# A change to a kernel

A Trainium2 kernel in Tile for eight cores. Each change is traced through the code before it is run; then its result is given, and at the end why.

## The inputs

From the reference program:

~~~python
D_MODEL = 1024
BATCH = 1
SEQ = 1024
DEPTH = 1
CHUNK = 64
CONV_WIDTH = D_MODEL
CONV_GROUPS = 16
CONV_K = 3
LRU_WIDTH = D_MODEL
LRU_HEADS = 16
LRU_HEAD_DIM = LRU_WIDTH // LRU_HEADS
LRU_CONV_K = 4
LRU_C = 8.0
D_FF = ((-(-8 * D_MODEL // 3)) + 255) // 256 * 256
RMS_EPS = 1e-6
IN_WIDTHS = (CONV_WIDTH, CONV_WIDTH, CONV_WIDTH, LRU_WIDTH, LRU_WIDTH, D_MODEL, D_MODEL)
IN_TOTAL = sum(IN_WIDTHS)
SPLIT_POINTS = tuple(int(v) for v in np.cumsum(IN_WIDTHS)[:-1])
kernel_name = "hybrid_shortconv_rglru_gated_merge"
_drawn_inputs = setup_float32
def setup_float32(seed: int = 0) -> dict:
    key = jax.random.key(0)
    ks = jax.random.split(key, 24)
    f32 = jnp.float32
    nrm = lambda k, shape, fan_in: jax.random.normal(k, shape, f32) * (fan_in ** -0.5)
    x = jax.random.normal(ks[0], (BATCH, SEQ, D_MODEL), f32)
    ln1_g = 1.0 + 0.02 * jax.random.normal(ks[1], (DEPTH, D_MODEL), f32)
    w_in = nrm(ks[2], (DEPTH, D_MODEL, IN_TOTAL), D_MODEL)
    conv_a_w = nrm(ks[3], (DEPTH, CONV_K, CONV_WIDTH), CONV_K)
    conv_b_w = nrm(ks[4], (DEPTH, LRU_CONV_K, LRU_WIDTH), LRU_CONV_K)
    conv_b_b = 0.02 * jax.random.normal(ks[5], (DEPTH, LRU_WIDTH), f32)
    lru_wa = nrm(ks[6], (DEPTH, LRU_HEADS, LRU_HEAD_DIM, LRU_HEAD_DIM), LRU_HEAD_DIM)
    lru_ba = 0.02 * jax.random.normal(ks[7], (DEPTH, LRU_WIDTH), f32)
    lru_wx = nrm(ks[8], (DEPTH, LRU_HEADS, LRU_HEAD_DIM, LRU_HEAD_DIM), LRU_HEAD_DIM)
    lru_bx = 0.02 * jax.random.normal(ks[9], (DEPTH, LRU_WIDTH), f32)
    u = jax.random.uniform(ks[10], (DEPTH, LRU_WIDTH), f32, 0.9, 0.999)
    s = u ** (1.0 / LRU_C)
    lru_lambda = jnp.log(s) - jnp.log1p(-s)
    w_out_a = nrm(ks[11], (DEPTH, CONV_WIDTH, D_MODEL), CONV_WIDTH)
    w_out_b = nrm(ks[12], (DEPTH, LRU_WIDTH, D_MODEL), LRU_WIDTH)
    gate_bias = 0.02 * jax.random.normal(ks[13], (DEPTH, 2, D_MODEL), f32)
    w_o = nrm(ks[14], (DEPTH, D_MODEL, D_MODEL), D_MODEL)
    ln2_g = 1.0 + 0.02 * jax.random.normal(ks[15], (DEPTH, D_MODEL), f32)
    w_ffn_gate = nrm(ks[16], (DEPTH, D_MODEL, D_FF), D_MODEL)
    w_ffn_up = nrm(ks[17], (DEPTH, D_MODEL, D_FF), D_MODEL)
    w_ffn_down = nrm(ks[18], (DEPTH, D_FF, D_MODEL), D_FF)
    final_g = 1.0 + 0.02 * jax.random.normal(ks[19], (D_MODEL,), f32)
    return {"x": x, "ln1_g": ln1_g, "w_in": w_in, "conv_a_w": conv_a_w,
            "conv_b_w": conv_b_w, "conv_b_b": conv_b_b, "lru_wa": lru_wa,
            "lru_ba": lru_ba, "lru_wx": lru_wx, "lru_bx": lru_bx,
            "lru_lambda": lru_lambda, "w_out_a": w_out_a, "w_out_b": w_out_b,
            "gate_bias": gate_bias, "w_o": w_o, "ln2_g": ln2_g,
            "w_ffn_gate": w_ffn_gate, "w_ffn_up": w_ffn_up,
            "w_ffn_down": w_ffn_down, "final_g": final_g}
def setup_float32(seed=0):
    import zlib
    import numpy as np
    out = dict(_drawn_inputs(seed))
    spreads = {}
    factors = {'ln1_g': 2.743,
     'lru_ba': 59.662,
     'lru_bx': 54.703,
     'gate_bias': 8.0,
     'ln2_g': 12.072,
     'final_g': 8.047,
     'conv_b_b': 4.791}
    for name, (base, spread) in spreads.items():
        noise = np.random.default_rng([zlib.crc32(name.encode()), seed]).standard_normal(out[name].shape)
        drawn = base * np.exp(spread * noise) if base else spread * noise
        out[name] = __import__('jax').numpy.asarray(drawn.astype(out[name].dtype))
    for name, factor in factors.items():
        out[name] = (out[name] * factor).astype(out[name].dtype)
    return out
def setup_inputs():
    return {k: jnp.asarray(v).astype(jnp.bfloat16) for k, v in setup_float32(0).items()}
~~~

## The kernel

This version passes the check below. Lines that stand in the diff are not repeated here, as marked.

~~~python
from concourse import bass, mybir
from concourse.libnrt import (
    PhysicalAddress,
    get_dma_mask_from_physical,
    logical_to_physical_core_id,
)
from concourse.kernels.custom_comms.operand import DstId, remote_transfer
from concourse.masks import make_identity
BF = mybir.dt.bfloat16
F32 = mybir.dt.float32
ACTF = mybir.ActivationFunctionType
ALU = mybir.AluOpType
D = 1024
S = 1024
P = 128
KB = 8
DFF2 = 1408
JB = 11
EPS = 1e-6
# ... lines 20 to 25 stand in the diff
        "lru_wa": (None, MESH, None, None),
        "lru_ba": (None, MESH),
        "lru_wx": (None, MESH, None, None),
        "lru_bx": (None, MESH),
        "lru_lambda": (None, MESH),
        "gate_bias": (None, None, MESH),
        "w_ffn_gate": (None, None, "hbm"),
        "w_ffn_up": (None, None, "hbm"),
        "w_ffn_down": (None, "hbm", None),
    }
def _phys(arm, r):
    base = arm.logical - arm.logical % 8
    return logical_to_physical_core_id(base + r, arm.node_id_4, trn_type="TRN2")
def _split(mask, n, taken=0):
    free = [e for e in range(16) if (mask & ~taken) >> e & 1][:n]
    assert len(free) == n
    return sum(1 << e for e in free)
def kernel(tc, ins, outs):
    nc = tc.nc
    out = outs[0]
    V, A, G, T, SY = nc.vector, nc.scalar, nc.gpsimd, nc.tensor, nc.sync
    x = ins["x"][0]
    w_in = ins["w_in"][0]
    E = mybir.EngineType
    from contextlib import ExitStack
    with ExitStack() as es:
        pp = es.enter_context(tc.sbuf_pool(name="persist", bufs=1))
# ... lines 53 to 58 stand in the diff
        rh = pp.tile([P, 640], F32, name="rh")
        rp = pp.tile([P, D], BF, name="rp")
        fin = pp.tile([P, 8, D], BF, name="fin")
        yas = pp.tile([P, 8, P], BF, name="yas")
        ybs = pp.tile([P, 8, P], BF, name="ybs")
        gsend = pp.tile([P, 8, 2, P], BF, name="gsend")
        hsend = pp.tile([P, 640], F32, name="hsend")
        ident2 = pp.tile([P, P], BF, name="ident2")
# ... lines 67 to 73 stand in the diff
        ln1c = pp.tile([P, 8], F32, name="ln1c")
        mhalf = pp.tile([P, 4], F32, name="mhalf")
        xo = pp.tile([P, D], BF, name="xo")
        woa = pp.tile([P, KB, D], BF, name="woa")
        wob = pp.tile([P, KB, D], BF, name="wob")
        wo = pp.tile([P, KB, D], BF, name="wo")
        wg = pp.tile([P, KB, DFF2], BF, name="wg")
# ... lines 81 to 115 stand in the diff
            for nm, ap, n in items:
                r0 = at.setdefault("n", 0)
                eng.dma_start(out=prow[r0 : r0 + n, :], in_=ap)
                at[nm] = r0
                at["n"] = r0 + n
        params(
            G,
            (
                ("gb", ins["conv_b_w"][0], 4),
                ("bb", ins["conv_b_b"][:, :], 1),
# ... lines 126 to 132 stand in the diff
                    out=t[h * 64 : h * 64 + 64, h * 64 : h * 64 + 64],
                    in_=ins[nm][0, h],
# ... lines 135 to 141 stand in the diff
        def load(o, i):
            d = SY.dma_start(out=o, in_=i)
            if len(big) >= 2:
                tc.add_manual_dep(
                    d.ins,
                    big[-2].ins.name,
                    mybir.DependencyInfo(mybir.DependencyClass.Sync, mybir.DependencyReason.DATA),
# ... lines 149 to 160 stand in the diff
            for k in range(0, n, step):
                e = min(n, k + step)
                load(w[:, k:e], src[:, k:e])
        def cols(w, nm):
            src = ins[nm][0].rearrange("(k p) c -> p k c", p=P)
            for j in range(0, JB, 4):
                c = slice(j * P, min(j + 4, JB) * P)
                for k in range(0, KB, 4):
# ... lines 169 to 177 stand in the diff
                ("ba", ins["lru_ba"][:, :], 1),
                ("bx", ins["lru_bx"][:, :], 1),
                ("lam", ins["lru_lambda"][:, :], 1),
                ("gbias", ins["gate_bias"][0], 2),
# ... lines 182 to 269 stand in the diff
                T.matmul(z[i][:], wst[i][:], st[h]["ub"][:], start=True, stop=True)
        def lru_act(h):
            zr, zi = st[h]["z"]
            tr = q2.tile([P, 512], F32, name="tr", tag="u")
            ti = q2.tile([P, 512], BF, name="ti")
            av = st[h]["av"] = q2.tile([P, 512], F32, name="av")
            tv = st[h]["tv"] = q2.tile([P, 512], BF, name="tv")
            A.activation(tr[:], zr[:], ACTF.Tanh, bias=cst[:, 3:4], scale=0.5)
            A.activation(ti[:], zi[:], ACTF.Tanh, bias=cst[:, 4:5], scale=0.5)
            A.activation(tv[:], tr[:], ACTF.Tanh, bias=cst[:, 2:3], scale=cst[:, 2:3])
            A.activation(av[:], tr[:], ACTF.Exp, bias=cst[:, 1:2], scale=cst[:, 1:2])
            A.activation(tr[:], av[:], ACTF.Square)
            st[h]["sq"], st[h]["ti"] = tr, ti
        def lru_iu(h):
            ti = st[h]["ti"]
            iu = st[h]["iu"] = q2.tile([P, 512], BF, name="iu")
            G.tensor_scalar(ti[:], ti[:], 1.0, None, ALU.add)
# ... lines 287 to 335 stand in the diff
                ACTF.Tanh,
                bias=cst[:, 5 + i : 6 + i],
                scale=0.5,
            )
        def a2a(src, dst, sem):
            for arm in tc.SwitchCoreId([E.Pool], n=512):
                me = arm.logical % 8
                ph = arm.pa.phys
                masks = [get_dma_mask_from_physical(ph, _phys(arm, d)) for d in range(8)]
                order = sorted(range(8), key=lambda d: (bin(masks[d]).count("1"), d))
                trs, taken = [], 0
                for d in order:
                    em = _split(masks[d], 2, taken)
                    taken |= em
                    pa = PhysicalAddress.from_phys(_phys(arm, d))
                    trs.append(
                        remote_transfer(
# ... lines 353 to 463 stand in the diff
        a2a(lambda d: f(gsend[:, d]), lambda m: f(rg[:, m]), sg)
        cc.wait_inc(sg, 16, acquire=[rg[:]])
        p1.close()
        z = es.enter_context(tc.sbuf_pool(name="ph2", bufs=1, reuse_waits="tile"))
        z2 = es.enter_context(tc.sbuf_pool(name="ph2b", bufs=2, reuse_waits="tile"))
        wu = z.tile([P, KB, DFF2], BF, name="wu")
        wd = z.tile([P, JB, D], BF, name="wd")
        gf = z.tile([P, D], BF, name="gf")
        cols(wu, "w_ffn_up")
        chunks(wd, "w_ffn_down", 2)
        SY.dma_start(out=gf[:], in_=ins["final_g"][:].partition_broadcast(P))
        mg = z.tile([P, KB, P], BF, name="mg")
        pab = {}
        def out_proj(i, mh):
            b = pab[i, mh] = bank()
            w, y = ((woa, rya), (wob, ryb))[i]
            for m in range(4):
                mm = mh * 4 + m
                for k in range(KB):
                    T.matmul(
                        b[:, m * P : (m + 1) * P],
                        w[:, k, mm * P : (mm + 1) * P],
                        y[:, k],
                        start=(k == 0),
                        stop=(k == KB - 1),
                    )
        def merge(mh):
            ms = slice(mh * 4, mh * 4 + 4)
            t1 = z2.tile([P, 4, P], BF, name="t1")
            t2 = z2.tile([P, 4, P], BF, name="t2")
            for i, tt in enumerate((t1, t2)):
                V.scalar_tensor_tensor(
                    tt[:],
                    rg[:, ms, i],
                    1.0,
                    pab[i, mh][:].rearrange("p (m r) -> p m r", r=P),
                    ALU.add,
                    ALU.mult,
                )
            V.tensor_tensor(mg[:, ms], t1[:], t2[:], ALU.add)
        out_proj(0, 0)
        out_proj(0, 1)
        out_proj(1, 0)
        merge(0)
        out_proj(1, 1)
        merge(1)
        x1 = z.tile([P, KB, P], BF, name="x1")
        sq = z.tile([P, KB, P], BF, name="sq")
        hs_v = hsend[:, :512].bitcast(BF).rearrange("p (k r) -> p k r", r=P)
        wb = [bank(), bank()]
        def w_o_mm(mh, kh):
            for m in range(4):
                mm = mh * 4 + m
                for k in range(kh * 4, kh * 4 + 4):
                    T.matmul(
                        wb[mh][:, m * P : (m + 1) * P],
                        wo[:, k, mm * P : (mm + 1) * P],
                        mg[:, k],
                        start=False,
                        stop=(k == KB - 1),
                        skip_group_check=True,
                    )
        for mm in range(KB):
            T.matmul(
                wb[mm // 4][:, mm % 4 * P : (mm % 4 + 1) * P],
                xo[:, mm * P : (mm + 1) * P],
                ident2[:],
                start=(mm % 4 == 0),
                stop=False,
                skip_group_check=True,
            )
        w_o_mm(0, 0)
        w_o_mm(1, 0)
        w_o_mm(0, 1)
        w_o_mm(1, 1)
        bv = bank()
        for mh in range(2):
            ms = slice(mh * 4, mh * 4 + 4)
            wv = wb[mh][:].rearrange("p (m r) -> p m r", r=P)
            g2 = g2h[:, ms].unsqueeze(2).to_broadcast([P, 4, P])
            V.tensor_tensor(hs_v[:, ms], wv, g2, ALU.mult)
            A.activation(sq[:, ms], wv, ACTF.Square, scale=0.5)
        V.tensor_tensor(sq[:, :4], sq[:, :4], sq[:, 4:], ALU.add)
        V.tensor_tensor(sq[:, :2], sq[:, :2], sq[:, 2:4], ALU.add)
        for mh in range(2):
            A.activation(
                x1[:, mh * 4 : mh * 4 + 4], wb[mh][:].rearrange("p (m r) -> p m r", r=P), ACTF.Copy, scale=0.5
            )
        dmy2 = z.tile([P, 4], F32, name="dmy2")
        rs_own = hsend[:, 512:640]
        vv = z.tile([P, P], F32, name="vv")
        def ffn_rstd():
            for k in range(2):
                T.matmul(bv[:, :P], ones[:], sq[:, k], start=(k == 0), stop=(k == 1))
            V.tensor_scalar(vv[:], bv[:, :P], 1.0 / D, EPS, ALU.mult, ALU.add)
            A.activation(vv[:], vv[:], ACTF.Sqrt)
# ... lines 560 to 580 stand in the diff
            hid = z.tile([P, JB, P], BF, name=f"hid{nm}")
            for j0 in range(0, JB, 4):
                n = min(4, JB - j0)
                bg, bu = bank(), bank()
                for b, w in ((bg, wg), (bu, wu)):
                    first = j0 == 0 and w is wg and nm == "own"
                    for ks in ((0, 1, 2, 3), (4, 5, 6, 7)) if first else (range(KB),):
                        for j in range(n):
                            for k in ks:
                                T.matmul(
                                    b[:, j * P : (j + 1) * P],
                                    w[:, k, (j0 + j) * P : (j0 + j + 1) * P],
                                    hv[:, k],
                                    start=(j == 0 and k == 0) if first else (k == 0),
                                    stop=(k == KB - 1),
                                    skip_group_check=first,
                                )
                    if j0 == 0 and w is wg and nm == "own":
                        ffn_rstd()
                rb = rsv.unsqueeze(1).to_broadcast([P, n, P])
                gg = z2.tile([P, 4, P], F32, name="gg")
                gs = z2.tile([P, 4, P], BF, name="gs")
                uu = z2.tile([P, 4, P], BF, name="uu")
                v3 = lambda b: b[:, : n * P].rearrange("p (j r) -> p j r", r=P)
                V.tensor_tensor(gg[:, :n], v3(bg), rb, ALU.mult)
                A.activation(gs[:, :n], gg[:, :n], ACTF.Silu)
                V.tensor_tensor(uu[:, :n], v3(bu), rb, ALU.mult)
                V.tensor_tensor(hid[:, j0 : j0 + n], gs[:, :n], uu[:, :n], ALU.mult)
            return hid
        def down(hid, n, b, last):
            for k in range(JB):
                T.matmul(
                    b[:], hid[:, k], wd[:, k, n * 512 : n * 512 + 512], start=(k == 0), stop=(k == JB - 1 and not last)
                )
        hid_own = gate_up(hsend, "own")
        hid_peer = gate_up(rh, "peer")
        A.activation(dmy2[:], mhalf[:], ACTF.Sqrt, scale=-1.0)
        psend = z.tile([P, D], BF, name="psend")
        bs = [bank(), bank()]
        down(hid_peer, 0, bs[0], False)
        V.tensor_copy(psend[:, :512], bs[0][:])
        down(hid_peer, 1, bs[1], False)
        V.tensor_copy(psend[:, 512:], bs[1][:])
        pair(psend[:], rp[:], spp)
        cc.wait_inc(spp, 16, acquire=[rp[:]])
        cuts = (0, 512, 896, 1024)
        fs = z.tile([P, 8], F32, name="fs")
        xg = z.tile([P, 896], F32, name="xg")
        jk = z.tile([P, D], BF, name="jk")
        fsend = z.tile([P, D], BF, name="fsend")
        for n in range(3):
            c0, c1 = cuts[n], cuts[n + 1]
            ns = slice(c0, c1)
            b = bank()
            bv_ = b[:, : c1 - c0]
            for m in range(c0 // P, c1 // P):
                T.matmul(
                    b[:, m * P - c0 : (m + 1) * P - c0],
                    x1[:, m],
                    ident[:],
                    start=(m == c0 // P),
                    stop=False,
                    skip_group_check=True,
                )
            for k in range(JB):
                T.matmul(
                    bv_, hid_own[:, k], wd[:, k, ns], start=False, stop=(n < 2 and k == JB - 1), skip_group_check=True
                )
            if n < 2:
                V.tensor_tensor(xg[:, ns], bv_, rp[:, ns], ALU.add)
                A.activation(jk[:, ns], xg[:, ns], ACTF.Square, accum_out=fs[:, n : n + 1])
            else:
                T.matmul(bv_, ident[:], rp[:, ns], start=False, stop=True, skip_group_check=True)
                A.activation(jk[:, ns], bv_, ACTF.Square, accum_out=fs[:, n : n + 1])
            if n == 0:
                V.tensor_scalar(fs[:, 4:5], fs[:, 0:1], D * EPS, 1.0 / D, ALU.add, ALU.mult)
            if n == 1:
                V.scalar_tensor_tensor(fs[:, 5:6], fs[:, 1:2], 1.0 / D, fs[:, 4:5], ALU.mult, ALU.add)
            if n < 2:
                V.tensor_tensor(xg[:, ns], xg[:, ns], gf[:, ns], ALU.mult)
        A.activation(fs[:, 3:4], fs[:, 2:3], ACTF.Sqrt, bias=fs[:, 5:6], scale=1.0 / D)
        V.reciprocal(fs[:, 3:4], fs[:, 3:4])
        V.scalar_tensor_tensor(fsend[:, 896:], bv_, fs[:, 3:4], gf[:, 896:], ALU.mult, ALU.mult)
        A.activation(fsend[:, 512:896], xg[:, 512:896], ACTF.Copy, scale=fs[:, 3:4])
        V.tensor_scalar(fsend[:, :512], xg[:, :512], fs[:, 3:4], None, ALU.mult)
        ov = out[0].rearrange("(r p) c -> p r c", p=P)
        SY.dma_start(out=ov[:, 0], in_=fsend[:])
        for arm in tc.SwitchCoreId([E.Pool], n=512):
            me = arm.logical % 8
            p0 = _phys(arm, 0)
            m = get_dma_mask_from_physical(arm.pa.phys, p0)
            if m == 0xFFFF:
                m = 0xFFFF if me < 2 else 0x00FF
            pa = PhysicalAddress.from_phys(p0)
            if me == 0:
                for r in range(1, 8):
                    cc.wait_inc(sfin[r], 16 if r == 1 else 8, acquire=[fin[:, r]])
                continue
            cc.remote_dma_fused(
                [
                    remote_transfer(
                        dst_ids=[DstId(rid=pa.rid, pnc=pa.pnc)],
                        dma_engine_mask=m,
                        remote_sem=sfin[me].sem,
                        src=fsend[:],
                        dst=fin[:, me],
                    )
# ... lines 688 to 691 stand in the diff
~~~

## The check

Each version is built for the chip and then run in the instruction-level simulator with its race detector on. The run must end, and the outputs must be finite and agree with the reference within bounds. A version can fail by a data race, a semaphore race, a deadlock, NaN or inf, wrong values, a read of memory that it has not written, or a refusal by the build. The simulator fills memory that was never written with NaN and refuses most reads of bytes that still belong to an earlier tile. Tile gives a tile its slot at its first write; tiles of one tag take their slots in the order in which the code first writes them, while other ready work may be reordered; a deadlock over slots is found when the kernel is built.

## Change 1, to the kernel above

~~~diff
--- before.py
+++ after.py
@@ -20,6 +20,7 @@
 MESH = ("core_a", "core_b", "hbm")
 def input_shard_spec():
     return {
+        "x": (None, "hbm", None),
         "conv_a_w": (None, None, MESH),
         "conv_b_w": (None, None, MESH),
         "conv_b_b": (None, MESH),
@@ -53,6 +54,7 @@
         ps = es.enter_context(tc.psum_pool(name="ps", bufs=8))
         def bank(dtype=F32, shape=None):
             return ps.tile(shape or [P, 512], dtype, tag="bank", name="bank")
+        xr = pp.tile([P, 2, KB, 256], BF, name="xr")
         rya = pp.tile([P, 8, P], BF, name="rya")
         ryb = pp.tile([P, 8, P], BF, name="ryb")
         rg = pp.tile([P, 8, 2, P], BF, name="rg")
@@ -67,7 +69,6 @@
         g2h = pp.tile([P, 8], F32, name="g2h")
         ident = pp.tile([P, P], BF, name="ident")
         ones = pp.tile([P, P], BF, name="ones")
-        onesf = pp.tile([P, P], F32, name="onesf")
         prow = pp.tile([32, P], BF, name="prow")
         prow1 = pp.tile([8, P], BF, name="prow1")
         par = pp.tile([P, 32], F32, name="par")
@@ -81,35 +82,40 @@
         cc = es.enter_context(
             tc.collective(
                 replica_groups=[list(range(8))],
-                shared_outs=[rya[:], ryb[:], rg[:], rh[:], rp[:], fin[:]],
-                sems=13,
+                shared_outs=[xr[:], rya[:], ryb[:], rg[:], rh[:], rp[:], fin[:]],
+                sems=14,
             )
         )
         sya, syb, sg, sh, spp = cc.sems[:5]
         sfin = cc.sems[5:13]
+        sx = cc.sems[13]
         es.enter_context(
             tc.manual_schedule(engines={E.PE, E.Activation, E.DVE, E.Pool, E.SP})
         )
         p1 = es.enter_context(ExitStack())
         q = p1.enter_context(tc.sbuf_pool(name="ph1", bufs=1))
         q2 = p1.enter_context(tc.sbuf_pool(name="ph1b", bufs=2))
-        qx = p1.enter_context(tc.sbuf_pool(name="phx", bufs=6))
+        qx = p1.enter_context(tc.sbuf_pool(name="phx", bufs=4))
         V.memset(prow[:], 0.0)
         make_identity(nc, ident[:])
+        eps = q.tile([P, 1], F32, name="eps")
+        V.memset(eps[:], EPS)
+        V.memset(ones[:], 1.0)
+        wz = q.tile([P, 512], BF, name="wz", tag="cvb")
+        V.memset(wz[:], 0.0)
         V.tensor_scalar(ident2[:], ident[:], 2.0, None, ALU.mult)
-        V.memset(ones[:], 1.0)
-        V.memset(onesf[:], 1.0)
         V.memset(mhalf[:], -0.5)
         wst = [q.tile([P, P], BF, name=f"wst{i}") for i in range(2)]
         for t in wst:
             V.memset(t[:], 0.0)
-        xbp = q.tile([P, S + 4], BF, name="xbp")
-        tap = q.tile([P, S + 4], BF, name="tap")
-        V.memset(xbp[:, 0:4], 0.0)
-        V.memset(tap[:, 0:4], 0.0)
+        xbp = q.tile([P, 2, 516], BF, name="xbp")
+        tap = q.tile([P, 2, 516], BF, name="tap")
+        for t in (xbp, tap):
+            V.memset(t[:, :, 0:4], 0.0)
         cst = q.tile([P, 8], F32, name="cst")
-        V.memset(cst[:], 0.0)
         dmy = q.tile([P, 8], F32, name="dmy")
+        flag = q.tile([P, 2], F32, name="flag")
+        V.memset(dmy[:], 1.0)
         at = {}
         A.dma_start(out=prow1[:], in_=ins["ln1_g"][0].rearrange("(k c) -> k c", c=P))
         def params(eng, items):
@@ -126,7 +132,7 @@
                 ("ga", ins["conv_a_w"][0], 3),
             ),
         )
-        A.activation(dmy[:], cst[:], ACTF.Softplus, scale=-1.0)
+        A.activation(dmy[:], dmy[:], ACTF.Sqrt)
         for t, nm in zip(wst, ("lru_wa", "lru_wx")):
             for h in range(2):
                 G.dma_start(
@@ -135,7 +141,8 @@
                 )
         def pcol(nm, i=0):
             return par[:, at[nm] + i : at[nm] + i + 1]
-        xT = q.tile([P, KB, S], BF, name="xT")
+        xT = q.tile([P, 2, KB, 256], BF, name="xT")
+        xl = [xT, xr]
         win = q.tile([P, 7, KB, P], BF, name="win")
         xt = {}
         big = []
@@ -149,12 +156,9 @@
                     reason="keep the rings short",
                 )
             big.append(d)
-        def load_x(t):
-            xt[t] = qx.tile([P, D], BF, name="xr")
-            SY.dma_start(out=xt[t][:], in_=x[t * P : (t + 1) * P, :])
         w4 = w_in.rearrange("(k p) c -> p k c", p=P)
         def load_w(g):
-            SY.dma_start(out=win[:, g], in_=w4[:, :, bass.ds(pid * P + g * D, P)])
+            load(win[:, g], w4[:, :, bass.ds(pid * P + g * D, P)])
         def chunks(w, nm, step):
             src = ins[nm][0].rearrange("(k p) c -> p k c", p=P)
             n = src.shape[1]
@@ -169,9 +173,11 @@
                     load(w[:, k : k + 4, c], src[:, k : k + 4, c])
         XB, CA, XA, BA, GB, GTA, GTB = 3, 1, 2, 0, 4, 5, 6
         for t in range(4):
-            load_x(t)
+            xt[t] = qx.tile([P, D], BF, name="xr")
+            SY.dma_start(out=xt[t][:], in_=x[t * P : (t + 1) * P, :])
         pid = SY.partition_id()
         load_w(XB)
+        load_w(CA)
         params(
             SY,
             (
@@ -182,88 +188,108 @@
                 ("ln2", ins["ln2_g"][0].rearrange("(k c) -> k c", c=P), 8),
             ),
         )
-        load_w(CA)
-        for t in range(4, 8):
-            load_x(t)
         for g in (XA, BA, GB, GTA, GTB):
             load_w(g)
-        SY.dma_start(out=xo[:], in_=x[bass.ds(pid * P, P), :])
+        SY.dma_start(out=xo[:], in_=x[bass.ds((pid // 2) * P, P), :])
         chunks(woa, "w_out_a", 2)
         chunks(wob, "w_out_b", 2)
         chunks(wo, "w_o", 2)
         cols(wg, "w_ffn_gate")
         ss = q.tile([P, 8], F32, name="ss")
         rs = q.tile([P, 8], F32, name="rs")
-        rsb = q.tile([P, 512], F32, name="rsb")
-        rsb2 = q.tile([P, 512], F32, name="rsb2")
-        hseq = q.tile([P, S], F32, name="hseq")
-        dg = q.tile([P, 4, P], F32, name="dg")
+        hseq = q.tile([P, 2, 512], F32, name="hseq")
+        hin = q.tile([P, 2], F32, name="hin")
         pt = bank(BF, [P, 1024])
         T.transpose(pt[:, :8], prow1[:], ident[:8, :8])
         V.tensor_copy(ln1c[:], pt[:, :8])
+        def pair(src, dst, sem):
+            for arm in tc.SwitchCoreId([E.Pool], n=512):
+                me = arm.logical % 8
+                pa = PhysicalAddress.from_phys(_phys(arm, me ^ 1))
+                cc.remote_dma_fused(
+                    [
+                        remote_transfer(
+                            dst_ids=[DstId(rid=pa.rid, pnc=pa.pnc)],
+                            dma_engine_mask=0xFFFF,
+                            remote_sem=sem.sem,
+                            src=src,
+                            dst=dst,
+                        )
+                    ]
+                )
         def sumsq(t):
-            junk = q.tile([P, D], BF, name=f"junk{t}", tag="junk")
-            A.activation(junk[:], xt[t][:], ACTF.Square, accum_out=ss[:, t : t + 1])
-        def rstd(t):
+            junk = q2.tile([P, D], BF, name="junk")
+            if t == 1:
+                V.scalar_tensor_tensor(
+                    junk[:], xt[t][:], 1.0, xt[t][:], ALU.mult, ALU.mult, accum_out=ss[:, t : t + 1]
+                )
+            else:
+                A.activation(junk[:], xt[t][:], ACTF.Square, accum_out=ss[:, t : t + 1])
+        def root_ss(t):
             c = slice(t, t + 1)
-            G.tensor_scalar(rs[:, c], ss[:, c], D * EPS, None, ALU.add)
-            G.tensor_tensor(rs[:, c], rs[:, c], mhalf[:, 0:1], ALU.pow)
+            A.activation(rs[:, c], ss[:, c], ACTF.Sqrt, bias=eps[:], scale=1.0 / D)
+        hn = {}
+        def scaled(t):
+            c = slice(t, t + 1)
+            hn[t] = q2.tile([P, D], BF, name="hs")
+            V.reciprocal(rs[:, c], rs[:, c])
+            V.tensor_scalar(hn[t][:], xt[t][:], rs[:, c], None, ALU.mult)
         def trans(src):
             pz = bank(BF, [P, KB, P])
             for k in range(KB):
                 T.transpose(pz[:, k], src[:, k * P : (k + 1) * P], ident[:])
             return pz
         def evac(t, pz):
-            g1 = ln1c[:].unsqueeze(2).to_broadcast([P, KB, P])
-            V.tensor_tensor(xT[:, :, t * P : (t + 1) * P], pz[:], g1, ALU.mult)
-        def scaled(t):
-            hn = q2.tile([P, D], BF, name="hs", tag="hs")
-            G.tensor_scalar(hn[:], xt[t][:], rs[:, t : t + 1], 32.0, ALU.mult, ALU.mult)
-            return hn
-        def proj(g, h, hook=None):
+            o = xT[:, t // 2, :, t % 2 * P : (t % 2 + 1) * P]
+            if t % 2 == 0:
+                V.tensor_copy(o, pz[:])
+            else:
+                A.activation(o, pz[:], ACTF.Copy)
+        def fold(g, eng, ks):
+            for k in ks:
+                eng.tensor_scalar(win[:, g, k], win[:, g, k], ln1c[:, k : k + 1], None, ALU.mult)
+        def proj(g, h, split=False):
             b = bank()
-            for k in range(KB):
-                if k == 4 and hook:
-                    hook()
-                T.matmul(
-                    b[:],
-                    win[:, g, k],
-                    xT[:, k, h * 512 : h * 512 + 512],
-                    start=(k == 0),
-                    stop=(k == KB - 1),
-                )
+            bv = b[:].rearrange("p (c r) -> p c r", c=2)
+            for c in (slice(0, 1), slice(1, 2)) if split else (slice(0, 2),):
+                for k in range(KB):
+                    T.matmul(
+                        bv[:, c],
+                        win[:, g, k],
+                        xl[h][:, c, k, :],
+                        start=(k == 0),
+                        stop=(k == KB - 1),
+                    )
             return b
         st = [{}, {}]
         r4 = lambda ap: ap.rearrange("p (d r) -> p d r", r=P)
-        hsl = lambda h: slice(h * 512, h * 512 + 512)
-        def norm_mul(o, b, h, sc=rsb):
-            V.tensor_tensor(o, b[:], sc[:], ALU.mult)
         def xb(h):
-            b = proj(XB, h)
-            A.activation(xbp[:, 4 + h * 512 : 516 + h * 512], b[:], ACTF.Copy)
-        def conv_b(h, ks):
-            o = h * 512
-            if 0 in ks:
+            b = proj(XB, h, h == 0)
+            A.activation(xbp[:, h, 4:516], b[:], ACTF.Copy)
+        def halo(t, n):
+            for h in range(2):
+                V.tensor_scalar(t[:, h, 4 - n : 4], t[:, 1 - h, 516 - n : 516], flag[:, h : h + 1], None, ALU.mult)
+        def conv_b(h, c):
+            if c.stop == 512:
                 st[h]["u"] = q2.tile([P, 512], F32, name="u", tag="u")
                 st[h]["ub"] = q2.tile([P, 512], BF, name="ub")
             u, ub = st[h]["u"], st[h]["ub"]
-            for k in ks:
-                src = xbp[:, 1 + o + k : 513 + o + k]
+            for k in range(4):
+                src = xbp[:, h, 1 + k + c.start : 1 + k + c.stop]
                 if k == 0:
-                    V.tensor_scalar(u[:], src, pcol("gb", 0), pcol("bb"), ALU.mult, ALU.add)
+                    V.tensor_scalar(u[:, c], src, pcol("gb", 0), pcol("bb"), ALU.mult, ALU.add)
                 else:
-                    V.scalar_tensor_tensor((ub if k == 3 else u)[:], src, pcol("gb", k), u[:], ALU.mult, ALU.add)
+                    V.scalar_tensor_tensor(
+                        (ub if k == 3 else u)[:, c], src, pcol("gb", k), u[:, c], ALU.mult, ALU.add
+                    )
         def c_a(h):
             b = proj(CA, h)
             ca = st[h]["ca"] = q2.tile([P, 512], F32, name="ca")
-            if h == 0:
-                norm_mul(ca[:], b, h, rsb2)
-            else:
-                A.activation(ca[:], b[:], ACTF.Copy)
+            A.activation(ca[:], b[:], ACTF.Copy)
         def x_a(h):
             st[h]["xa"] = proj(XA, h)
         def x_a2(h):
-            V.tensor_tensor(tap[:, 4 + h * 512 : 516 + h * 512], st[h]["xa"][:], st[h]["ca"][:], ALU.mult)
+            V.tensor_tensor(tap[:, h, 4:516], st[h]["xa"][:], st[h]["ca"][:], ALU.mult)
         def gates_mm(h):
             z = st[h]["z"] = [bank(), bank()]
             for i in range(2):
@@ -287,49 +313,37 @@
             G.tensor_tensor(iu[:], ti[:], st[h]["ub"][:], ALU.mult)
         def lru_tv(h):
             V.scalar_tensor_tensor(st[h]["tv"][:], st[h]["sq"][:], 1.0, st[h]["tv"][:], ALU.add, ALU.mult)
-        def conv_a(h):
-            o = h * 512
-            cv = q.tile([P, 512], F32, name=f"cv{h}", tag="cv")
-            cvb = st[h]["cvb"] = q.tile([P, 512], BF, name=f"cvb{h}", tag="cvb")
-            V.tensor_scalar(cv[:], tap[:, 2 + o : 514 + o], pcol("ga", 0), None, ALU.mult)
-            V.scalar_tensor_tensor(cv[:], tap[:, 3 + o : 515 + o], pcol("ga", 1), cv[:], ALU.mult, ALU.add)
-            V.scalar_tensor_tensor(cvb[:], tap[:, 4 + o : 516 + o], pcol("ga", 2), cv[:], ALU.mult, ALU.add)
+        def root(h):
+            A.activation(st[h]["tv"][:], st[h]["tv"][:], ACTF.Sqrt, scale=0.25)
+        def conv_a(h, c):
+            if c.stop == 512:
+                st[h]["cv"] = q.tile([P, 512], F32, name=f"cv{h}")
+                st[h]["cvb"] = q.tile([P, 512], BF, name=f"cvb{h}", tag="cvb" if h == 0 else "cvb1")
+            cv, cvb = st[h]["cv"], st[h]["cvb"]
+            src = lambda k: tap[:, h, 2 + k + c.start : 2 + k + c.stop]
+            V.tensor_scalar(cv[:, c], src(0), pcol("ga", 0), None, ALU.mult)
+            V.scalar_tensor_tensor(cv[:, c], src(1), pcol("ga", 1), cv[:, c], ALU.mult, ALU.add)
+            V.scalar_tensor_tensor(cvb[:, c], src(2), pcol("ga", 2), cv[:, c], ALU.mult, ALU.add)
         def b_a(h):
             st[h]["ba"] = proj(BA, h)
         def y_a(h):
-            b = st[h]["ba"]
-            o = yas[:, h * 4 : h * 4 + 4]
-            if h == 0:
-                ba = q.tile([P, 512], BF, name="bav")
-                norm_mul(ba[:], b, h)
-                V.tensor_tensor(o, r4(st[h]["cvb"][:]), r4(ba[:]), ALU.mult)
-            else:
-                V.tensor_tensor(o, r4(st[h]["cvb"][:]), r4(b[:]), ALU.mult)
+            V.tensor_tensor(yas[:, h * 4 : h * 4 + 4], r4(st[h]["cvb"][:]), r4(st[h]["ba"][:]), ALU.mult)
         def g_b(h):
             st[h]["gb"] = proj(GB, h)
-        def g_b2(h):
-            gl = st[h]["gl"] = q2.tile([P, 512], F32, name="gl")
-            norm_mul(gl[:], st[h]["gb"], h)
         def gelu(h):
             glb = st[h]["glb"] = q2.tile([P, 512], BF, name="glb")
-            A.activation(glb[:], (st[h]["gl"] if h == 0 else st[h]["gb"])[:], ACTF.Gelu_apprx_tanh)
-        def root(h):
-            A.activation(st[h]["tv"][:], st[h]["tv"][:], ACTF.Sqrt, scale=0.25)
-        def scan(h):
-            tv, iu, av = st[h]["tv"], st[h]["iu"], st[h]["av"]
-            V.tensor_tensor(iu[:], iu[:], tv[:], ALU.mult)
-            init = 0.0 if h == 0 else hseq[:, 511:512]
-            V.tensor_tensor_scan(hseq[:, hsl(h)], av[:], iu[:], init, ALU.mult, ALU.add)
+            A.activation(glb[:], st[h]["gb"][:], ACTF.Gelu_apprx_tanh)
+        def lru_in(h):
+            V.tensor_tensor(st[h]["iu"][:], st[h]["iu"][:], st[h]["tv"][:], ALU.mult)
+        def scan(h, init):
+            V.tensor_tensor_scan(hseq[:, h], st[h]["av"][:], st[h]["iu"][:], init, ALU.mult, ALU.add)
+        def carry(h):
+            V.tensor_scalar(hin[:, h : h + 1], hseq[:, 1 - h, 511:512], flag[:, h : h + 1], None, ALU.mult)
+            return hin[:, h : h + 1]
         def y_b(h):
-            V.tensor_tensor(ybs[:, h * 4 : h * 4 + 4], r4(hseq[:, hsl(h)]), r4(st[h]["glb"][:]), ALU.mult)
+            V.tensor_tensor(ybs[:, h * 4 : h * 4 + 4], r4(hseq[:, h]), r4(st[h]["glb"][:]), ALU.mult)
         def gate(i, h):
-            st[h]["gt", i] = proj((GTA, GTB)[i], h)
-        def gate2(i, h):
-            b = st[h]["gt", i]
-            if h == 0:
-                gl = q2.tile([P, 512], F32, name="gl")
-                norm_mul(gl[:], b, h)
-                b = gl
+            b = proj((GTA, GTB)[i], h)
             A.activation(
                 gsend[:, h * 4 : h * 4 + 4, i],
                 r4(b[:]),
@@ -353,111 +367,109 @@
                             dst_ids=[DstId(rid=pa.rid, pnc=pa.pnc)],
                             dma_engine_mask=em,
                             remote_sem=sem.sem,
-                            src=src(d),
+                            src=src((d & 1 ^ me & 1) * 4 + d // 2),
                             dst=dst(me),
                         )
                     )
                 cc.remote_dma_fused(trs)
-        for t in range(4):
-            sumsq(t)
-            rstd(t)
-            evac(t, trans(xt[t]))
-        for i in range(4):
-            V.tensor_scalar(dg[:, i], ident[:], rs[:, i : i + 1], 32.0, ALU.mult, ALU.mult)
-        b = bank()
-        for c in range(2):
-            for k in range(KB):
-                T.matmul(
-                    b[:, c * 256 : c * 256 + 256],
-                    win[:, XB, k],
-                    xT[:, k, c * 256 : c * 256 + 256],
-                    start=(k == 0),
-                    stop=(k == KB - 1),
-                )
-        pr = bank()
-        T.matmul(pr[:], onesf[:], dg[:].rearrange("p i r -> p (i r)"), start=True, stop=True)
-        A.activation(rsb[:], pr[:], ACTF.Copy)
-        sumsq(4)
-        A.activation(rsb2[:], pr[:], ACTF.Square)
+        full, lead_b, lead_a = slice(0, 512), slice(0, 3), slice(0, 2)
+        warm = bank()
+        for _ in range(4):
+            T.matmul(warm[:], ones[:], wz[:], start=True, stop=True)
+        sumsq(0)
+        root_ss(0)
+        sumsq(1)
+        scaled(0)
+        pz0 = trans(hn[0])
+        sumsq(2)
+        root_ss(1)
+        scaled(1)
+        pz1 = trans(hn[1])
+        root_ss(2)
+        sumsq(3)
+        root_ss(3)
+        scaled(2)
+        pz2 = trans(hn[2])
+        evac(0, pz0)
+        evac(1, pz1)
+        scaled(3)
+        pz3 = trans(hn[3])
+        fold(XB, G, range(4))
+        fold(XB, V, range(4, 8))
+        evac(2, pz2)
+        evac(3, pz3)
+        pair(xT[:, 0].rearrange("p k r -> p (k r)"), xr[:, 0].rearrange("p k r -> p (k r)"), sx)
+        fold(CA, G, range(4))
+        fold(CA, V, range(4, 8))
+        pair(xT[:, 1].rearrange("p k r -> p (k r)"), xr[:, 1].rearrange("p k r -> p (k r)"), sx)
+        cc.wait_inc(sx, 32, acquire=[xr[:]])
+        xb(0)
         T.transpose(pt[:, 512:544], prow[:], ident[:32, :32])
         V.tensor_copy(par[:], pt[:, 512:544])
-        norm_mul(xbp[:, 4:516], b, 0)
-        hn = {}
-        def scaled_v(t):
-            hn[t] = q2.tile([P, D], BF, name="hs", tag="hs")
-            V.tensor_scalar(hn[t][:], xt[t][:], rs[:, t : t + 1], 32.0, ALU.mult, ALU.mult)
-        rstd(4)
-        hn[4] = scaled(4)
-        sumsq(5)
-        rstd(5)
-        sumsq(6)
-        rstd(6)
-        sumsq(7)
-        rstd(7)
+        fold(XA, G, range(8))
+        for arm in tc.SwitchCoreId([E.Pool], n=512):
+            odd = float(arm.logical % 2)
+            G.memset(flag[:, 0:1], odd)
+            G.memset(flag[:, 1:2], 1.0 - odd)
+        fold(BA, G, range(8))
+        c_a(0)
+        conv_b(0, full)
+        x_a(0)
         A.activation(cst[:, 0:1], pcol("lam"), ACTF.Softplus, scale=-1.0)
-        conv_b(0, (0, 1, 2, 3))
-        c_a(0)
-        x_a(0)
-        gates_mm(0)
-        scaled_v(5)
         x_a2(0)
-        pz4 = trans(hn[4])
-        pz5 = trans(hn[5])
-        evac(4, pz4)
         V.tensor_scalar(cst[:, 3:4], pcol("ba"), 0.5, None, ALU.mult)
         V.tensor_scalar(cst[:, 4:5], pcol("bx"), 0.5, None, ALU.mult)
         V.tensor_scalar(cst[:, 1:2], cst[:, 0:1], -4.0, None, ALU.mult)
         V.tensor_scalar(cst[:, 2:3], cst[:, 0:1], 4.0, None, ALU.mult)
-        evac(5, pz5)
-        hn[6] = scaled(6)
-        scaled_v(7)
-        b_a(0)
-        pz6 = trans(hn[6])
-        pz7 = trans(hn[7])
-        lru_act(0)
-        evac(6, pz6)
-        evac(7, pz7)
-        g_b(0)
-        lru_tv(0)
-        root(0)
-        A.activation(dmy[:], dmy[:], ACTF.Tanh)
-        conv_a(0)
         V.tensor_scalar(cst[:, 5:7], par[:, at["gbias"] : at["gbias"] + 2], 0.5, None, ALU.mult)
         V.tensor_scalar(g2h[:], par[:, at["ln2"] : at["ln2"] + 8], 0.5, None, ALU.mult)
+        conv_a(0, full)
+        xb(1)
+        A.activation(dmy[:], dmy[:], ACTF.Tanh)
+        fold(GB, G, range(8))
+        fold(GTA, G, range(8))
+        b_a(0)
+        halo(xbp, 3)
+        conv_b(0, lead_b)
+        gates_mm(0)
+        conv_b(1, full)
+        c_a(1)
+        lru_act(0)
+        gates_mm(1)
         G.memset(fin[:].bitcast(F32), 0.0)
+        fold(GTB, G, range(8))
         lru_iu(0)
+        x_a(1)
+        lru_act(1)
+        lru_iu(1)
+        lru_tv(0)
+        x_a2(1)
+        b_a(1)
+        halo(tap, 2)
+        conv_a(0, lead_a)
+        lru_tv(1)
+        root(0)
+        root(1)
+        conv_a(1, full)
         y_a(0)
-        xb(1)
-        g_b2(0)
-        conv_b(1, (0, 1, 2, 3))
-        c_a(1)
-        x_a(1)
-        x_a2(1)
-        gates_mm(1)
-        b_a(1)
-        lru_act(1)
-        scan(0)
-        lru_iu(1)
-        conv_a(1)
-        lru_tv(1)
-        root(1)
+        g_b(0)
         y_a(1)
         a2a(lambda d: yas[:, d], lambda m: rya[:, m], sya)
+        lru_in(0)
+        scan(0, 0.0)
+        lru_in(1)
+        scan(1, carry(1))
+        scan(0, carry(0))
+        gelu(0)
         g_b(1)
-        gelu(0)
         gelu(1)
-        scan(1)
         y_b(0)
         y_b(1)
         a2a(lambda d: ybs[:, d], lambda m: ryb[:, m], syb)
         gate(0, 0)
         gate(1, 0)
-        gate2(0, 0)
-        gate2(1, 0)
         gate(0, 1)
-        gate2(0, 1)
         gate(1, 1)
-        gate2(1, 1)
         cc.wait_inc(sya, 16, acquire=[rya[:]])
         cc.wait_inc(syb, 16, acquire=[ryb[:]])
         f = lambda ap: ap.rearrange("p a r -> p (a r)")
@@ -560,21 +572,6 @@
             V.reciprocal(rs_own, vv[:])
             pair(hsend[:], rh[:], sh)
             cc.wait_inc(sh, 16, acquire=[rh[:]])
-        def pair(src, dst, sem):
-            for arm in tc.SwitchCoreId([E.Pool], n=512):
-                me = arm.logical % 8
-                pa = PhysicalAddress.from_phys(_phys(arm, me ^ 1))
-                cc.remote_dma_fused(
-                    [
-                        remote_transfer(
-                            dst_ids=[DstId(rid=pa.rid, pnc=pa.pnc)],
-                            dma_engine_mask=0xFFFF,
-                            remote_sem=sem.sem,
-                            src=src,
-                            dst=dst,
-                        )
-                    ]
-                )
         def gate_up(hT, nm):
             hv = hT[:, :512].bitcast(BF).rearrange("p (k r) -> p k r", r=P)
             rsv = hT[:, 512:640]
@@ -688,4 +685,4 @@
                 ]
             )
         for r in (1, 2, 4, 5, 6, 3, 7):
-            SY.dma_start(out=ov[:, r], in_=fin[:, r])
+            SY.dma_start(out=ov[:, r % 2 * 4 + r // 2], in_=fin[:, r])
~~~

### Trace

1. The diff, in order.
 - `"x": (None, "hbm", None)`: each core now holds 512 rows of x.
 - Adds `xr` [P,2,8,256] bf16 in persist and in `shared_outs`. Drops `onesf`.
 - `sems=14`, `sx = cc.sems[13]`. `phx` goes from 6 to 4 slots.
 - Adds `eps`, `wz` (tag "cvb"), `flag`. Reshapes `xbp`/`tap` to [P,2,516]. Drops the memset of `cst`; `dmy` is memset to 1.
 - `xT` becomes [P,2,8,256]. `load_w` goes through `load`. `xo` uses `(pid // 2) * P`.
 - `pair` moves up. Norm becomes `root_ss`, `scaled`, `evac`, and ln1 goes into `win` by `fold`.
 - `proj` reads `xl[h]`. Adds `halo`, split convolutions, `carry`, `hin`, and two-pass `scan`.
 - a2a source index, the schedule, and the final row index of `out` change.

2. Row ownership. The mesh ends in "hbm", and weight slices use `pid * P` beside MESH-sharded parameters, so the hbm index is pid % 2. Even cores hold rows 0–511 and odd cores hold 512–1023. `xo` takes local block pid//2, with a last start of 3*128 = 384 and end of 512, which is in bounds. Core d thus owns global block (d%2)*4 + d//2.

 The a2a source `(d & 1 ^ me & 1) * 4 + d // 2` parses as (d&1)^(me&1). For me=0: d=0 gives slot 0, d=1 gives 4, d=7 gives 7. For me=5: d=5 gives 2, d=4 gives 6 (remote half, block 2). Slots 0–3 are the local half and 4–7 the peer's. Output `r % 2 * 4 + r // 2`: r=1 gives 4, r=6 gives 3, r=7 gives 7, and core 0 writes 0. Every block is written once.

3. Can the x exchange be read early or hang? Each `pair` uses mask 0xFFFF, so it adds 16 to the peer's `sx`, and two add 32. `cc.wait_inc(sx, 32, acquire=[xr[:]])` needs both. The Trainium skill's DMA page warns that DMAs sharing a semaphore can satisfy a partial count early. Here the only wait is for the full total, so neither can be missing. Both sends stand before the wait in Pool order and read only what local evacuations write, so neither send waits for the peer's. The first reader of `xr` is `xb(1)`, after the acquire.

4. Layout of `xT`. `evac(t)` writes `xT[:, t//2, :, t%2*128:...]`: t=0 gives chunk 0 columns 0–127, t=3 gives chunk 1 columns 128–255. Chunk 0 is complete after t=0,1, chunk 1 after t=2,3, and the pairs are issued after those. The matmul moving operand `xl[h][:, c, k, :]` is [P,2,256], 512 columns into one bank. With `split`, the c=1 group starts only after the c=0 group has ended, so its clearing of written bits breaks no open sum.

5. Norm. `root_ss` gives sqrt(ss/1024 + 1e-6), `V.reciprocal` inverts it, and `scaled` applies it. That equals the old pow and 32 factor. `sumsq(1)` on VectorE computes x*1*x with a float32 `accum_out`; the sum form there is less certain, since the Trainium skill does not say how this op chooses its accumulation. `fold` multiplies each `win[:, g, k]` by ln1c column k, and partition p of block k is row k*128+p, which agrees. XB, CA, XA, BA, GB, GTA and GTB are each folded over all eight k, once, before their first `proj`. GpSimd touches only SBUF there.

6. Slots in `hs` and `junk` (2 each). `hn[2]` waits for `trans(hn[0])`, which stands earlier on TensorE; `hn[3]` waits for `trans(hn[1])`. No cycle. The four `xt` tiles fit 4 slots. `cvb0` takes the slot of `wz`, last read by the warm matmuls. `cvb1` has its own tag.

7. PSUM, 8 banks. In order of first write: pt, warm, pz0–pz3, xb0, ca0, xa0, xb1, ba0, z0 pair, ca1, z1 pair, xa1, ba1, gb0, gb1, four gates. If reuse were cyclic, xa0 would take pt's bank. The `par` copy is queued on VectorE before `x_a2(0)` and needs only the transpose after `xb(0)`. In that case ba0 would take pz0's, z0 would take pz1's and pz2's, z1 would take xb0's and ca0's, and gb0 would take ba0's, freed by `y_a(0)`, which does not need gb0. At most seven stay live around `x_a(1)`. No bank cycle.

8. Tag "u": u0, u1, tr0, tr1. tr0 waits for u0, last used by `conv_b(0, lead_b)`, before `lru_act(0)`. tr1 waits for u1, finished in `conv_b(1, full)`. This closes.

9. Halo. `halo(xbp, 3)` writes columns 1–3 from 513–515 of the other half, times flag. Odd cores have flag0=1, so the local half follows the peer's. Even cores have flag1=1. The convolution at k=0 reads column 1+t, hence token t-3. For k=3 the slice ends at 516. `lead_b` redoes tokens 0–2 from the k=0 product, and `gates_mm(0)` follows. For `tap`, columns 2–3 come from 514–515, and `lead_a` redoes 0–1 before `y_a(0)`. Columns 0–3 were zeroed before the first pass, so no NaN enters. `flag` is set in the Pool arms before `halo`; each arm writes both columns.

10. Scan. Even: half 0 from 0, half 1 from its last value, half 0 again from 0*finite. Odd: half 0 provisional, half 1 from 0, half 0 again from half 1's last value. Each `carry` is evaluated before its scan. `iu` is multiplied by `tv` only once, in `lru_in`. Correct for both parities.

11. Removed writes. `cst` columns 0–6 are each written before use, and column 7 is not read. `dmy` is set first. `onesf`, `rsb`, `dg` have no remaining readers. `mhalf` keeps its memset.

12. Space grows in phase 2 by `xr`. Persist: shared buffers 37376, sends 10752, ident2 256, small tiles 1232, xo 2048, woa/wob/wo 49152, wg 22528, together 123344. ph2: 69168. ph2b: 6144*2 = 12288. The sum is 204800 bytes against about 212992 usable. Phase 1: about 37600 + 30720 + 8192 over persist, near 199900. Both fit.

13. Is `xT` overwritten while still being sent? It lies in `ph1`, and `wu` or `wd` reuse that space. The old remote sources were persistent or never reused. The reuse waits for the accessors of the tile, and the send is traced as one. Whether that covers the local completion of a remote send is not shown. In time, the overlapping `win` is read until `gate(1, 1)`, long after.

14. `load_w` through `load` adds waits on `big[-2]` only, always an earlier DMA on the same queue, so none waits forward. `par` rows: 8 + 5 + 8 = 21 of 32.

15. Weighing. Index maps, counts, halos, banks and space close. The riskiest new access is the read of `xr` in `xb(1)`, closed by `cc.wait_inc(sx, 32, acquire=[xr[:]])`. The residual doubts are the reuse of `xT` after its send, then the VectorE `accum_out`. Neither is shown to fail, so the forecast is a pass.

Verdict before the run: it passes the check (chance of passing: 77 in 100).

### Result

The version passed the check.

## Why change 1 passed

A near version failed with a data race:

~~~text
concourse.bass_interp.WorkerRaceCondition: Worker process crashed during simulation: 1 (exit code 1)
Worker 1 raised bass_rust.RaceCondition: Multi-core race on fin_106: prior op issued by core 0, current op issued by core 6 (detected on core 0)
WRITE(fin_106) without proper synchronization with prior op WRITE(fin_106) which is core 0 Pool instruction #69, but this WRITE is only synchronized with core 0 Pool instructions through #68.
Prior Instruction I-2542 :  PL Memset out=[dt.float32@fin_106_set:[[4096, 128], [1, 4096]]] mode=Const constant=0  update:S[Pool_88]++1 layer=timed_kernel
[cut]
~~~

From that version to this one:

~~~diff
--- before.py
+++ after.py
@@ -437,4 +437,5 @@
         lru_act(0)
         gates_mm(1)
+        G.memset(fin[:].bitcast(F32), 0.0)
         fold(GTB, G, range(8))
         lru_iu(0)
@@ -442,5 +443,4 @@
         lru_act(1)
         lru_iu(1)
-        G.memset(fin[:].bitcast(F32), 0.0)
         lru_tv(0)
         x_a2(1)
~~~

The place where it could most easily have broken is the clear of `fin` on core 0. Other cores later write `fin[:, me]` there by remote DMA, and they can know that the clear is done only through data that core 0 sends after its completion.

In this version `G.memset(fin[:].bitcast(F32), 0.0)` stands before `fold(GTB, G, range(8))`, `lru_iu(0)` and `lru_iu(1)`. `lru_in` on VectorE reads both `iu` tiles, so it waits for Pool counts past the memset. The chain goes on through `scan` and `y_b` to the send of `ybs`. Each peer's `out_proj(1, ...)` reads the acquired `ryb`, and its `fsend` follows from that.

The near version puts the memset behind `lru_iu(1)`. No later Pool compute instruction printed before the final send feeds a send. Core 6 is therefore "only synchronized with core 0 Pool instructions through #68", and the memset is #69. #68 is likely the last multiply of `lru_iu(1)`. The later sends in Pool order do not carry the memset's completion.

The rule comes from the message, joined to the code: a peer's write is ordered behind those Pool instructions whose completion was waited for ahead of a send that the peer waits for. In the kernel before the change, the memset also stood ahead of `lru_iu(0)`.

On a chip. No chip run of this version is shown, and a pass in the simulator leaves that open.

The trace in hindsight. The step that decided the forecast was 15, resting on steps 2 to 12, but no step examined the memset of `fin` or what orders it before the peers' writes. Step 3 is false in "Both sends stand before the wait in Pool order": `cc.wait_inc` executes nothing here. The matmuls of `xb(1)` that read `xr` wait for 32, so its conclusion stands.

Recounted: 204800 bytes in phase 2, about 199800 in phase 1, 21 rows of `par`, and the order of first writes in step 7 all hold. Step 13 rested on unseen allocator behaviour. The pass settles, for the simulator only, its doubt about `xT` and step 5's doubt about `accum_out`.

To carry over. When Pool work is reordered in a multi-core kernel, for each local clear of a buffer that peers write, find what waits for its completion before a send that reaches those peers before they write: a later instruction on the same engine whose result feeds the data sent, or a wait or an explicit drain on the sending engine. A send that merely follows the clear in Pool order is not enough.
